# A change to a kernel

A Trainium2 kernel in Tile for eight cores. Each change is traced through the code before it is run; then its result is given, and at the end why.

## The inputs

From the reference program:

~~~python
D_MODEL = 1024
BATCH = 1
SEQ = 2048
DEPTH = 1
GRID_W = 64
HEAD_DIM = 64
ATTN_WIDTH = D_MODEL // 2
N_HEADS = ATTN_WIDTH // HEAD_DIM
N_KV_HEADS = max(1, N_HEADS // 4)
KV_WIDTH = N_KV_HEADS * HEAD_DIM
CONV_CH = D_MODEL - ATTN_WIDTH
CONV_GROUPS = 8
CONV_GROUP_DIM = CONV_CH // CONV_GROUPS
MIX_WIDTH = ATTN_WIDTH + CONV_CH
IN_COLS = ATTN_WIDTH + 2 * KV_WIDTH + 2 * CONV_CH
CONV_WIDTH = 31
FFN_CONV_WIDTH = 3
D_FF = (11 * D_MODEL // 4 + 127) // 128 * 128
ROPE_THETA = 10000.0
ROPE_FREQS = HEAD_DIM // 4
Q_BLOCK = 128
EPS = 1e-6
ALPHA = (2.0 * DEPTH) ** 0.25
BETA = (8.0 * DEPTH) ** -0.25
kernel_name = "hybrid_attn_conformer_convffn_deepnorm_adaln"
_first_inputs = setup_float32
_narrow_inputs = setup_float32
~~~

The reference program's inputs, by name, type and shape, before any split over the cores:

~~~text
x: bfloat16 [1, 2048, 1024]
c: bfloat16 [1, 1024]
w_ada: bfloat16 [1, 1024, 6144]
b_ada: bfloat16 [1, 6144]
w_in: bfloat16 [1, 1024, 1792]
q_norm_g: bfloat16 [1, 64]
k_norm_g: bfloat16 [1, 64]
conv_dw_w: bfloat16 [1, 31, 512]
conv_dw_b: bfloat16 [1, 512]
conv_ln_g: bfloat16 [1, 512]
conv_ln_b: bfloat16 [1, 512]
w_conv_pw2: bfloat16 [1, 512, 512]
attn_out_g: bfloat16 [1, 8, 64]
conv_out_g: bfloat16 [1, 8, 64]
w_o: bfloat16 [1, 1024, 1024]
ln1_g: bfloat16 [1, 1024]
ln1_b: bfloat16 [1, 1024]
w_up: bfloat16 [1, 1024, 5632]
ffn_dw_w: bfloat16 [1, 3, 5632]
ffn_dw_b: bfloat16 [1, 5632]
w_down: bfloat16 [1, 2816, 1024]
ln2_g: bfloat16 [1, 1024]
ln2_b: bfloat16 [1, 1024]
~~~

## The kernel

This version passes the check below.

~~~python
from contextlib import ExitStack
import numpy as np
import concourse.bass as bass
import concourse.tile as tile
from concourse import libnrt, mybir
f32 = mybir.dt.float32
f32r = mybir.dt.float32r
bf = mybir.dt.bfloat16
AF = mybir.ActivationFunctionType
ALU = mybir.AluOpType
AX = mybir.AxisListType
PSUM = bass.MemoryType.PSUM
G8 = [list(range(8))]
EPS = 1e-6
ALPHA = 2.0 ** 0.25
def input_shard_spec():
    eight = ("core_a", "core_b", "hbm")
    return {"c": (None, eight), "w_ada": (None, eight, None)}
def _tables():
    s = 2048
    inv = (10000.0 ** (-np.arange(16, dtype=np.float32) / np.float32(16))).astype(np.float32)
    t = np.arange(s)
    ar = (t // 64).astype(np.float32)[:, None] * inv
    ac = (t % 64).astype(np.float32)[:, None] * inv
    ang = np.concatenate([ar, ar, ac, ac], 1)
    ang = np.concatenate([ang, ang], 1).T
    cs = np.stack([np.cos(ang), np.sin(ang)], 1).astype(np.float32)
    rt = np.zeros((128, 128), np.float32)
    for b in range(0, 128, 32):
        for d in range(16):
            rt[b + 16 + d, b + d] = -1.0
            rt[b + d, b + 16 + d] = 1.0
    bo = np.zeros((128, 128), np.float32)
    bo[:64, :64] = 1 / 64
    bo[64:, 64:] = 1 / 64
    mk = np.ones((8, 128, 2), np.float32)
    mk[0, :, 0] = 0
    mk[7, :, 1] = 0
    id32 = np.tile(np.eye(32, dtype=np.float32), (4, 1))
    neg = np.zeros((128, 2), np.float32)
    neg[64, 0] = neg[0, 1] = -1.0
    consts = np.concatenate([np.eye(128, dtype=np.float32), rt, bo, id32, neg], 1)
    return np.ascontiguousarray(cs), np.ascontiguousarray(consts), mk
def weave(main, side, lo=0, hi=None):
    n = len(main) if hi is None else hi
    done = 0
    for i, step in enumerate(main):
        step()
        want = len(side) if i >= n - 1 else max(0, (i + 1 - lo)) * len(side) // max(1, n - lo)
        while done < want:
            side[done]()
            done += 1
    for k in range(done, len(side)):
        side[k]()
def kernel(tc, ins, outs):
    nc = tc.nc
    out = outs[0]
    PE, DVE, ACT, POOL, SP = nc.tensor, nc.vector, nc.scalar, nc.gpsimd, nc.sync
    pid = nc.partition_id()
    cs_np, const_np, mk_np = _tables()
    cs_d = nc.inline_tensor(cs_np)
    const_d = nc.inline_tensor(const_np)
    mk_d = nc.inline_tensor(mk_np)
    x = ins["x"][0]
    w_in = ins["w_in"][0].rearrange("(k p) n -> p k n", p=128)
    es = ExitStack()
    pool = lambda name, **kw: es.enter_context(tc.tile_pool(name=name, **kw))
    P = pool("pers", bufs=1)
    WU = pool("wup", bufs=3)
    W = pool("work", bufs=2)
    DR = es.enter_context(tc.tile_pool(name="dram", bufs=1, space=bass.MemoryType.DRAM))
    PS = ExitStack()
    ps = PS.enter_context(tc.tile_pool(name="ps1", bufs=1, space=PSUM))
    T = lambda shape, dt, name: P.tile(shape, dt, name=name)
    ring = {"b": ["s0", "s1"], "m": ["m0", "m1"], "x": ["x0"], "pv": ["pv"], "g": ["x0", "pv", "s0", "s1"]}
    def pt_(kind, name, shape, dt=f32):
        tag = ring[kind].pop(0)
        ring[kind].append(tag)
        return ps.tile(list(shape), dt, name=name, tag=tag, bufs=1)
    def pb(name, shape=(128, 512), dt=f32):
        return pt_("b", name, shape, dt)
    def px(name, shape=(128, 512), dt=f32):
        return pt_("x", name, shape, dt)
    MAN = ExitStack()
    MAN.enter_context(tc.manual_schedule(engines={mybir.EngineType.PE, mybir.EngineType.DVE, mybir.EngineType.Activation,
                                                  mybir.EngineType.Pool, mybir.EngineType.SP}))
    E1 = ExitStack()
    e1 = E1.enter_context(tc.tile_pool(name="e1", bufs=1, side="right"))
    E0 = ExitStack()
    e0 = E0.enter_context(tc.tile_pool(name="e0", bufs=1, side="right"))
    AT = ExitStack()
    at = AT.enter_context(tc.tile_pool(name="at", bufs=1))
    A_ = lambda shape, dt, name: at.tile(shape, dt, name=name)
    cc_t = T([128, 1], bf, "c_sb")
    SP.dma_start(out=cc_t[:], in_=ins["c"].rearrange("o p -> p o"))
    xo = T([128, 2, 1024], bf, "xo")
    wada = e0.tile([128, 2048], bf, name="wada")
    for t in range(2):
        SP.dma_start(out=xo[:, t, :], in_=x[bass.ds(pid * 256 + t * 128, 128), :])
    SP.dma_start(out=wada[:], in_=ins["w_ada"][0][:, 0:2048])
    cf = T([128, 418], f32r, "cf")
    POOL.dma_start(out=cf[:], in_=const_d[:, :])
    ident, rotT, bones, id32 = cf[:, 0:128], cf[:, 128:256], cf[:, 256:384], cf[:, 384:416]
    rows1 = e1.tile([128, 128], bf, name="rows1")
    off = {"b_ada": 0, "q_norm_g": 48, "k_norm_g": 49}
    SP.dma_start(out=rows1[0:48, :], in_=ins["b_ada"][0].rearrange("(r p) -> r p", p=128))
    wkv = e1.tile([128, 8, 256], bf, name="wkv")
    SP.dma_start(out=wkv[:], in_=w_in[:, :, 512:768])
    wqb = e1.tile([128, 8, 512], bf, name="wqb")
    SP.dma_start(out=wqb[:, 0:4, :], in_=w_in[:, 0:4, 0:512])
    xh = e1.tile([32, 1024], bf, name="xh")
    SP.dma_start(out=xh[0:16, :], in_=x[bass.ds(((pid + 7) % 8) * 256 + 240, 16), :])
    SP.dma_start(out=xh[16:32, :], in_=x[bass.ds(((pid + 1) % 8) * 256, 16), :])
    mk = T([128, 2], f32, "mk")
    SP.dma_start(out=mk[:], in_=mk_d[bass.ds(pid, 1), :, :].rearrange("o p f -> (o p) f"))
    ACT.preload_act_table_set("natural_log_exp_and_others")
    epst = T([128, 1], f32, "epst")
    DVE.memset(epst[:], EPS)
    onet = T([128, 1], f32, "onet")
    DVE.memset(onet[:], 1.0)
    nhalf = T([128, 8], f32, "nhalf")
    POOL.memset(nhalf[:], -0.5)
    EG = T([128, 10, 16], bf, "EG")
    POOL.memset(EG[:], 0.0)
    ones512b = T([128, 128], bf, "ones512b")
    DVE.memset(ones512b[:], 1 / 512)
    vown = A_([128, 2, 2, 65], bf, "vown")
    DVE.memset(vown[:, :, :, 64:65], 1.0)
    mpad = A_([128, 2, 4, 65], f32r, "mpad")
    DVE.memset(mpad[:].bitcast(f32), 0.0)
    mB = A_([128, 2, 4], f32r, "mB")
    se = T([128, 1], f32, "se")
    DVE.tensor_scalar(se[:], cc_t[:], -43.0, None, op0=ALU.max)
    ACT.activation(se[:], se[:], AF.Exp, scale=-1.0)
    for n in ("q_norm_g", "k_norm_g"):
        for kv in range(2):
            ACT.dma_start(out=rows1[off[n]:off[n] + 1, kv * 64:kv * 64 + 64], in_=ins[n][0:1, :])
    cdw = e1.tile([31, 512], bf, name="cdw")
    ACT.dma_start(out=cdw[:], in_=ins["conv_dw_w"][0])
    DVE.tensor_scalar(se[:], se[:], 1.0, None, op0=ALU.add)
    sr = T([128, 1], f32, "sr")
    DVE.reciprocal(sr[:], se[:])
    sc = T([128, 1], f32, "sc")
    DVE.tensor_tensor(sc[:], cc_t[:], sr[:], op=ALU.mult)
    shl = T([128, 2], bf, "shl")
    DVE.tensor_copy(shl[:, 0:1], sc[:])
    DVE.tensor_tensor(shl[:, 1:2], sc[:], shl[:, 0:1], op=ALU.subtract)
    KA = A_([128, 8, 256], f32r, "KA")
    KB = A_([128, 8, 256], f32r, "KB")
    qa = A_([128, 4, 256], f32r, "qa")
    qb = A_([128, 4, 256], f32r, "qb")
    POOL.memset(qa[64:128].bitcast(f32), 0.0)
    POOL.memset(qb[0:64].bitcast(f32), 0.0)
    def stats_a(st, rows=128):
        mv = W.tile([128, 2], f32, name="mv", bufs=3)
        DVE.bn_aggr(mv[0:rows, :], st[0:rows, :, :].rearrange("p a b -> p (a b)"))
        ve = W.tile([128, 1], f32, name="ve", bufs=3)
        rs = W.tile([128, 1], f32, name="rs", bufs=3)
        DVE.tensor_scalar(ve[0:rows, :], mv[0:rows, 1:2], EPS, None, op0=ALU.add)
        POOL.tensor_tensor(rs[0:rows, :], ve[0:rows, :], nhalf[0:rows, 0:1], op=ALU.pow)
        return mv, rs
    def stats_b(mv, rs, rows=128):
        nb = W.tile([128, 1], f32, name="nb", bufs=3)
        DVE.scalar_tensor_tensor(nb[0:rows, :], mv[0:rows, 0:1], -1.0, rs[0:rows, :], op0=ALU.mult, op1=ALU.mult)
        return nb
    def bn(st, src, h, rows=128):
        DVE.bn_stats(st[0:rows, h, :], src[:, h * 512:h * 512 + 512])
    new_st = lambda: W.tile([128, 2, 6], f32, name="st6", bufs=3)
    mod = T([128, 48], f32, "mod")
    mod1 = T([128, 16], f32, "mod1")
    nrow1 = 84
    vec = T([128, nrow1], f32, "vec")
    identb = T([128, 128], bf, "identb")
    def mod_mm(lo, hi, wsrc):
        n = hi - lo
        pm = (pb if lo == 0 else px)("pmod")
        for m in range(n):
            PE.matmul(pm[:, 2 * m:2 * m + 2], lhsT=wsrc[:, m * 128:m * 128 + 128], rhs=shl[:], start=True, stop=True)
        part = T([128, n], f32, f"part{lo}")
        DVE.tensor_reduce(part[:], pm[:, 0:2 * n].rearrange("p (m t) -> p m t", t=2), axis=AX.X, op=ALU.add)
        return part
    def mod_gather(lo, hi, part):
        allp = T([128, 8, hi - lo], f32, f"allp{lo}")
        with tc.collective(replica_groups=G8, shared_outs=[allp[:]], sems=1) as cc:
            cc.remote_dma_broadcast_einops(allp[:], part[:], remote_sem=cc.sems[0], repeat="R p f -> S p R f")
            cc.wait_inc(cc.sems[0], 16, acquire=[allp[:]])
        return allp
    def mod_sum(lo, hi, allp):
        DVE.tensor_reduce(mod[:, lo:hi], allp[:].rearrange("p r m -> p m r"), axis=AX.X, op=ALU.add)
        DVE.tensor_tensor(mod[:, lo:hi], mod[:, lo:hi], vec[:, lo:hi], op=ALU.add)
    xn = e0.tile([128, 2, 1024], f32r, name="xn")
    st0, st1 = new_st(), new_st()
    bn(st0, xo[:, 0, :], 0)
    bn(st0, xo[:, 0, :], 1)
    m0 = stats_a(st0)
    bn(st1, xo[:, 1, :], 0)
    nb0 = stats_b(*m0)
    ACT.activation(xn[:, 0, :], xo[:, 0, :], AF.Identity, bias=nb0[:], scale=m0[1][:])
    bn(st1, xo[:, 1, :], 1)
    m1_ = stats_a(st1)
    part0 = mod_mm(0, 16, wada)
    wglu = e1.tile([128, 8, 1024], bf, name="wglu")
    nb1 = stats_b(*m1_)
    ACT.activation(xn[:, 1, :], xo[:, 1, :], AF.Identity, bias=nb1[:], scale=m1_[1][:])
    DVE.tensor_copy(identb[:], ident.bitcast(f32))
    allp0 = mod_gather(0, 16, part0)
    ptm = [pt_("m", "ptr", [128, 4, 256]) for _ in range(2)]
    def x_tr(t):
        for d in range(8):
            PE.transpose(ptm[d // 4][:, d % 4, t * 128:128 + t * 128].bitcast(f32r), xn[:, t, d * 128:d * 128 + 128], ident)
    x_tr(0)
    pv = pb("pvec", (128, 128), bf)
    PE.transpose(pv[:, 0:50], rows1[0:50, :], identb[0:50, 0:50])
    x_tr(1)
    wqk = e1.tile([128, 8, 640], f32r, name="wqk")
    def cast(eng, kh, kv):
        for k in range(kh * 4, kh * 4 + 4, 2):
            eng.tensor_copy(wqk[:, k:k + 2, 0:512].rearrange("p k (j c) -> p k j c", c=128)[:, :, :, kv * 64:kv * 64 + 64],
                            wqb[:, k:k + 2, kv * 256:kv * 256 + 256].rearrange("p k (j d) -> p k j d", d=64))
    DVE.tensor_copy(wqk[:, :, 512:640], wkv[:, :, 0:128])
    DVE.tensor_copy(vec[:, 0:50], pv[:, 0:50])
    cast(POOL, 0, 0)
    cast(POOL, 0, 1)
    mod_sum(0, 16, allp0)
    DVE.tensor_scalar(mod1[:, 0:8], mod[:, 8:16], 1.0, None, op0=ALU.add)
    for t_ in (wqb, wglu):
        DVE.tensor_copy(t_[:, 4, t_.shape[2] - 1:t_.shape[2]], mod[:, 0:1])
    for kh in (1,):
        SP.dma_start(out=wqb[:, kh * 4:kh * 4 + 4, :], in_=w_in[:, kh * 4:kh * 4 + 4, 0:512])
    cs = A_([128, 2, 256], f32, "cs")
    SP.dma_start(out=cs[:], in_=cs_d[:, :, bass.ds(pid * 256, 256)])
    SP.dma_start(out=wglu[:, :, 512:1024], in_=w_in[:, :, 1280:1792])
    o = 64
    for n in ("conv_dw_b", "conv_ln_g", "conv_ln_b"):
        off[n] = o
        for r in range(2):
            SP.dma_start(
                out=rows1[o + 2 * r:o + 2 * r + 2, :].rearrange("u (c i) -> u c i", i=64),
                in_=ins[n][0].rearrange("(u c r i) -> r u c i", u=2, c=2, r=2)[r])
        o += 4
    off["attn_out_g"] = o
    for kv in range(2):
        SP.dma_start(out=rows1[o:o + 4, kv * 64:kv * 64 + 64], in_=ins["attn_out_g"][0, kv * 4:kv * 4 + 4, :])
    o += 4
    off["conv_out_g"] = o
    SP.dma_start(out=rows1[o:o + 4, :], in_=ins["conv_out_g"][0].rearrange("(r k) d -> r (k d)", k=2))
    nrow1 = 84
    u32 = e1.tile([128, 8, 256], f32r, name="u32")
    u16 = e1.tile([128, 8, 288], bf, name="u16")
    pqk = pb("pq")
    for i, d in enumerate((0, 4, 1, 5, 2, 6, 3, 7)):
        pt = ptm[d // 4][:, d % 4, :]
        if d < 4:
            ACT.activation(u32[:, d, :], pt, AF.Identity, bias=mod[:, d:d + 1], scale=mod1[:, d:d + 1])
        else:
            DVE.tensor_scalar(u32[:, d, :], pt, mod1[:, d:d + 1], mod[:, d:d + 1], op0=ALU.mult, op1=ALU.add)
        PE.matmul(pqk[:, 0:256], lhsT=wqk[:, d, 512:640], rhs=u32[:, d, :], start=i == 0, stop=i == 7)
    E0.close()
    QW = ExitStack()
    qw = QW.enter_context(tc.tile_pool(name="qw", bufs=1, side="right"))
    xhn = e1.tile([32, 1024], bf, name="xhn")
    kown = A_([128, 256], f32r, "kown")
    VA = A_([128, 8, 2, 2, 65], bf, "VA")
    def qk_a(pq, n, gname):
        sq = qw.tile([128, 512], f32r, name="sq", bufs=2)
        qg = qw.tile([128, 512], f32r, name="qg", bufs=2)
        ACT.activation(sq[:, 0:n], pq[:, 0:n], AF.Square)
        og = off[gname]
        if n == 256:
            DVE.tensor_scalar(qg[:, 0:n], pq[:, 0:n], vec[:, og:og + 1], None, op0=ALU.mult)
        else:
            ACT.activation(qg[:, 0:n], pq[:, 0:n], AF.Copy, scale=vec[:, og:og + 1])
        return sq, qg
    def qk_p(sq, qg, n):
        pms = pb("pms")
        PE.matmul(pms[:, 0:n], lhsT=bones, rhs=sq[:, 0:n], start=True, stop=True)
        pr = pb("prot")
        PE.matmul(pr[:, 0:n], lhsT=rotT, rhs=qg[:, 0:n], start=True, stop=True)
        return qg, pms, pr
    def qk_b(qg, pms, pr, n, last=False):
        lg = qw.tile([128, 512], f32, name="lg", bufs=1)
        ACT.activation(lg[:, 0:n], pms[:, 0:n], AF.Ln, bias=epst[:])
        ACT.activation(lg[:, 0:n], lg[:, 0:n], AF.Exp, scale=-0.5)
        if last:
            ACT.preload_act_table_set("exp_and_others")
        nt = n // 256
        v3 = lambda ap: ap[:, 0:n].rearrange("p (j t) -> p j t", t=256)
        cosb = cs[:, 0:1, :].to_broadcast([128, nt, 256])
        sinb = cs[:, 1:2, :].to_broadcast([128, nt, 256])
        t1 = qw.tile([128, 512], f32, name="t1", bufs=1)
        t2 = qw.tile([128, 512], f32, name="t2", bufs=1)
        (DVE if n == 256 else POOL).tensor_tensor(v3(t1), v3(qg[:].bitcast(f32)), cosb, op=ALU.mult)
        DVE.tensor_tensor(v3(t2), v3(pr), sinb, op=ALU.mult)
        DVE.tensor_tensor(t2[:, 0:n], t2[:, 0:n], t1[:, 0:n], op=ALU.add)
        return t2, lg
    def q_mm(pq, jj, ks, js=(0, 1)):
        for k in ks:
            for j in js:
                PE.matmul(pq[:, j * 256:j * 256 + 256], lhsT=wqk[:, k, (jj * 2 + j) * 128:(jj * 2 + j) * 128 + 128],
                          rhs=u32[:, k, :], start=k == 0 and j == js[0], stop=k == 7, skip_group_check=True)
    def q_fin(jj, t2, lg):
        for q, lo in ((qa, 0), (qb, 64)):
            h = slice(lo, lo + 64)
            DVE.tensor_tensor(q[h, jj * 2:jj * 2 + 2, :].rearrange("p j t -> p (j t)"), t2[h, :], lg[h, :], op=ALU.mult)
    hT = A_([128, 4, 288], bf, "hT")
    sgs, pgs, pas = {}, {}, {}
    def glu_g(g):
        pgs[g] = pt_("g", "pgg", [128, 512])
        for k in range(8):
            c0 = 512 + g * 128
            PE.matmul(pgs[g][:, 0:288], lhsT=wglu[:, k, c0:c0 + 128], rhs=u16[:, k, :], start=k == 0, stop=k == 7)
    def glu_t(g):
        sgs[g] = qw.tile([128, 288], f32, name="sg", bufs=2)
        ACT.activation(sgs[g][:], pgs[g][:, 0:288], AF.Tanh, scale=0.5)
    def glu_a(g):
        pas[g] = pt_("g", "pga", [128, 512])
        for k in range(8):
            PE.matmul(pas[g][:, 0:288], lhsT=wglu[:, k, g * 128:g * 128 + 128], rhs=u16[:, k, :], start=k == 0, stop=k == 7)
    def glu_h(g):
        DVE.scalar_tensor_tensor(hT[:, g, :], sgs[g][:], 1.0, pas[g][:, 0:288], op0=ALU.add, op1=ALU.mult)
    sth = new_st()
    bn(sth, xh[:], 0, 32)
    bn(sth, xh[:], 1, 32)
    mh, rh = stats_a(sth, 32)
    sq, qg = qk_a(pqk, 256, "k_norm_g")
    cast(POOL, 1, 0)
    cast(POOL, 1, 1)
    pq0 = pt_("m", "pq0", [128, 512])
    ks_ = qk_p(sq, qg, 256)
    DVE.tensor_scalar(xhn[:], xh[:], mh[0:32, 0:1], rh[0:32, :], op0=ALU.subtract, op1=ALU.mult)
    q_mm(pq0, 0, range(4))
    t2, lg = qk_b(*ks_, 256)
    DVE.tensor_tensor(kown[:], t2[:, 0:256], lg[:, 0:256], op=ALU.mult)
    for c in range(2):
        DVE.tensor_copy(u16[:, 4 * c:4 * c + 4, 16:272], u32[:, 4 * c:4 * c + 4, :].bitcast(f32))
    zb = lambda lo, c: cf[lo:lo + 64, c:c + 1].bitcast(f32).unsqueeze(2).to_broadcast([64, 8, 256])
    ACT.copy(KA[64:128, :, :], zb(64, 416))
    id64b = T([128, 64], bf, "id64b")
    DVE.tensor_tensor(id64b[:], identb[:, 0:64], identb[:, 64:128], op=ALU.add)
    onesb = T([128, 128], bf, "onesb")
    DVE.memset(onesb[:], 1.0)
    dgw = A_([128, 4, 31, 64], bf, "dgw")
    def dg(g, lo, hi):
        POOL.tensor_tensor(dgw[:, g, lo:hi], id64b[:].unsqueeze(1).to_broadcast([128, hi - lo, 64]),
                           cw[:, g, lo:hi].unsqueeze(2).to_broadcast([128, hi - lo, 64]), op=ALU.mult)
    with tc.collective(replica_groups=G8, shared_outs=[KA[0:64, :, :], KB[64:128, :, :], VA[:]], sems=2) as cc:
        cc.remote_dma_broadcast_einops(KA[0:64, :, :], kown[0:64, :], remote_sem=cc.sems[0], repeat="R p f -> S p R f")
        cc.remote_dma_broadcast_einops(KB[64:128, :, :], kown[64:128, :], remote_sem=cc.sems[0],
                                       repeat="R p f -> S p R f")
        q_mm(pq0, 0, range(4, 8))
        ph = pb("phalo", (128, 8, 32), bf)
        for d in range(8):
            PE.transpose(ph[:, d, :], xhn[:, d * 128:d * 128 + 128], identb[0:32, 0:32])
        ht = qw.tile([128, 8, 32], bf, name="ht", tag="ht", bufs=1)
        b3 = lambda ap: ap.unsqueeze(2).to_broadcast([128, 8, 32])
        DVE.tensor_tensor(ht[:], ph[:], b3(mod1[:, 0:8]), op=ALU.mult)
        DVE.tensor_tensor(ht[:], ht[:], b3(mod[:, 0:8]), op=ALU.add)
        DVE.tensor_copy(wglu[:, 0, 0:1], ht[:, 0, 0:1])
        SP.dma_start(out=wglu[:, :, 0:256], in_=w_in[:, :, 768:1024])
        SP.dma_start(out=wglu[:, :, 256:512], in_=w_in[:, :, 1024:1280])
        DVE.tensor_scalar(u16[:, :, 0:16], ht[:, :, 0:16], mk[:, 0:1], None, op0=ALU.mult)
        DVE.tensor_scalar(u16[:, :, 272:288], ht[:, :, 16:32], mk[:, 1:2], None, op0=ALU.mult)
        sq0, qg0 = qk_a(pq0, 512, "q_norm_g")
        pvv = pt_("b", "pvv", [128, 2, 2, 64])
        for t in range(2):
            for k in range(8):
                PE.matmul(pvv[:, t], lhsT=u16[:, k, 16 + t * 128:144 + t * 128], rhs=wkv[:, k, 128:256], start=k == 0, stop=k == 7)
        DVE.tensor_copy(vown[:, :, :, 0:64], pvv[:])
        cc.remote_dma_broadcast_einops(VA[:].rearrange("p r a b c -> p r (a b c)"),
                                       vown[:].rearrange("p a b c -> p (a b c)"),
                                       remote_sem=cc.sems[1], repeat="R p f -> S p R f")
        pv2 = pt_("pv", "pvec2", [128, 5, 128], bf)
        pv4 = pb("pvec3", (128, 128), bf)
        PE.transpose(pv4[:, 0:nrow1 - 64], rows1[64:nrow1, :], identb[64:nrow1, 64:nrow1])
        for g in range(4):
            PE.transpose(pv2[:, g, 0:31], cdw[:, g * 128:g * 128 + 128], identb[0:31, 0:31])
        cw = A_([128, 4, 31], bf, "cw")
        DVE.tensor_scalar(cw[:], pv2[:, 0:4, 0:31], 0.5, None, op0=ALU.mult)
        DVE.tensor_copy(vec[:, 64:nrow1], pv4[:, 0:nrow1 - 64])
        vech = T([128, 8], f32, "vech")
        DVE.tensor_scalar(vech[:], vec[:, off["conv_ln_g"]:off["conv_ln_g"] + 8], 0.5, None, op0=ALU.mult)
        glu_g(0)
        ACT.copy(KB[0:64, :, :], zb(0, 417))
        p0 = qk_p(sq0, qg0, 512)
        pq1 = pt_("m", "pq1", [128, 512])
        q_mm(pq1, 1, range(8), (0, 1))
        glu_g(1)
        t2, lg = qk_b(*p0, 512)
        q_fin(0, t2, lg)
        sq1, qg1 = qk_a(pq1, 512, "q_norm_g")
        p1 = qk_p(sq1, qg1, 512)
        t2, lg = qk_b(*p1, 512, True)
        glu_t(0)
        glu_t(1)
        dg(0, 0, 16)
        cc.wait_inc(cc.sems[0], 32, acquire=[KA[0:64, :, :], KB[64:128, :, :]])
        cc.wait_inc(cc.sems[1], 16, acquire=[VA[:]])
    fin1 = lambda: q_fin(1, t2, lg)
    wup = ins["w_up"][0].rearrange("(k p) n -> p k n", p=128)
    def load_wu(ch):
        wt = (wu2 if 3 <= ch < 6 or ch > 8 else WU).tile([128, 8, 2, 256], bf, name="wu", tag="wu", bufs=3)
        if ch < 3:
            POOL.tensor_copy(wt[:, 0, :, 0:1], VA[:, 0, 0, 0, 0:1].unsqueeze(1).to_broadcast([128, 2, 1]))
        for vg in range(2):
            SP.dma_start(out=wt[:, :, vg, :], in_=wup[:, :, vg * 2816 + ch * 256:vg * 2816 + ch * 256 + 256])
        return wt
    wadb = wqb[:].rearrange("p k n -> p (k n)")
    POOL.tensor_copy(wadb[:, 0:1], VA[:, 0, 0, 0, 0:1])
    SP.dma_start(out=wadb, in_=ins["w_ada"][0][:, 2048:6144])
    wts = [load_wu(ch) for ch in range(3)]
    dg(0, 16, 31)
    for g in range(1, 4):
        dg(g, 0, 31)
    mixT = T([128, 8, 256], bf, "mixT")
    def smax(qt, jp):
        qs = slice(qt * 128, qt * 128 + 128)
        js = slice(jp * 2, jp * 2 + 2)
        m4 = W.tile([128, 2, 2, 4], f32, name="m4")
        def step(ji, ch):
            j = jp * 2 + ji
            mx = pt_("m", "mx", [128, 2, 512])
            PE.matmul(mx[:, 0, :], lhsT=qa[0:64, j, qs],
                      rhs=KA[0:64, ch * 2:ch * 2 + 2, :].rearrange("p r t -> p (r t)"), start=True, stop=True)
            PE.matmul(mx[:, 1, :], lhsT=qb[64:128, j, qs],
                      rhs=KB[64:128, ch * 2:ch * 2 + 2, :].rearrange("p r t -> p (r t)"), start=True, stop=True)
            DVE.tensor_reduce(m4[:, ji, :, ch], mx[:], axis=AX.X, op=ALU.max)
            if ji == 1 and ch == 3:
                DVE.tensor_reduce(mpad[:, qt, js, 64], m4[:, :, 0, :], axis=AX.X, op=ALU.max)
                DVE.tensor_reduce(mB[:, qt, js], m4[:, :, 1, :], axis=AX.X, op=ALU.max)
        def rows():
            pmx = pt_("m" if qt == 1 and jp == 0 else "x", "pmx", (128, 4, 128))
            for ji in range(2):
                PE.matmul(pmx[0:65, ji, :], lhsT=mpad[:, qt, jp * 2 + ji, :], rhs=ident, start=True, stop=True)
            for ji in range(2):
                PE.matmul(pmx[0:1, 2 + ji, :], lhsT=mB[:, qt, jp * 2 + ji:jp * 2 + ji + 1], rhs=ident, start=True, stop=True)
            ACT.copy(qa[64:65, js, qs], pmx[64:65, 0:2, :])
            ACT.copy(qb[0:1, js, qs], pmx[0:1, 2:4, :])
        return [lambda a=a, b=b: step(a, b) for a in range(2) for b in range(4)], rows
    S0, R0 = smax(0, 0)
    S1, R1 = smax(0, 1)
    S2, R2 = smax(1, 0)
    S3, R3 = smax(1, 1)
    S0[0]()
    glu_a(0)
    S0[1]()
    fin1()
    glu_h(0)
    glu_g(2)
    S0[2]()
    glu_t(2)
    glu_a(1)
    S0[3]()
    glu_h(1)
    glu_g(3)
    S0[4]()
    glu_t(3)
    glu_a(2)
    S0[5]()
    glu_h(2)
    glu_a(3)
    S0[6]()
    S0[7]()
    part1 = mod_mm(16, 48, wadb)
    allp1 = mod_gather(16, 48, part1)
    R0()
    glu_h(3)
    MAN.close()
    QW.close()
    E1.close()
    E2 = ExitStack()
    e2 = E2.enter_context(tc.tile_pool(name="e2", bufs=1, side="right"))
    E3 = ExitStack()
    e3 = E3.enter_context(tc.tile_pool(name="e3", bufs=1, side="right"))
    wpw = e3.tile([128, 4, 512], bf, name="wpw")
    for c in range(2):
        for r in range(2):
            SP.dma_start(out=wpw[64 * c:64 * c + 64, 2 * r:2 * r + 2, :],
                         in_=ins["w_conv_pw2"][0].rearrange("(u c r i) n -> c r i u n", u=2, c=2, r=2)[c, r])
    wo = e2.tile([128, 8, 1024], bf, name="wo")
    wo_d = ins["w_o"][0]
    SP.dma_start(out=wo[:, 4:8, :], in_=wo_d[512:1024, :].rearrange("(k p) n -> p k n", p=128))
    for kv in range(2):
        SP.dma_start(out=wo[kv * 64:kv * 64 + 64, 0:4, :],
                     in_=wo_d[kv * 256:kv * 256 + 256, :].rearrange("(j d) n -> d j n", d=64))
    hc = e3.tile([128, 4, 256], bf, name="hc")
    pc = []
    def conv_begin():
        cm = pt_("m", "pcm", [128, 2, 512])
        ring["m"].pop()
        pc.extend(cm[:, r, :].rearrange("p (u t) -> p u t", u=2) for r in range(2))
    def conv_end():
        for r in range(2):
            for u in range(2):
                q = 2 * r + u
                o_ = off["conv_dw_b"] + q
                if r:
                    DVE.tensor_scalar(hc[:, q, :], pc[r][:, u, :], vec[:, o_:o_ + 1], None, op0=ALU.add)
                else:
                    ACT.activation(hc[:, q, :], pc[r][:, u, :], AF.Identity, bias=vec[:, o_:o_ + 1])
        ring["m"] = ["m0", "m1"]
    def taps(u, lo, hi):
        for t in range(lo, hi):
            for c in range(2):
                for r in range(2):
                    PE.matmul(pc[r][64 * c:64 * c + 64, u, :], lhsT=dgw[64 * r:64 * r + 64, 2 * u + c, t, :],
                              rhs=hT[64 * r:64 * r + 64, 2 * u + c, 1 + t:257 + t], start=t == 0, stop=t == 30,
                              tile_position=(64 * r, 64 * c))
    cuts = [0, 4, 8, 12, 16, 20, 24, 28, 31]
    conv = [conv_begin] + [lambda u=u, i=i: taps(u, cuts[i], cuts[i + 1]) for u in range(2) for i in range(8)]
    def gates():
        mod_sum(16, 48, allp1)
        DVE.tensor_scalar(mod1[:, 8:16], mod[:, 32:40], 1.0, None, op0=ALU.add)
        gcol = T([128, 2, 8], f32r, "gcol")
        DVE.tensor_copy(gcol[:, 0, :], mod[:, 16:24])
        DVE.tensor_copy(gcol[:, 1, :], mod[:, 40:48])
        pgt = px("pgt", (16, 128))
        PE.transpose(pgt[:].bitcast(f32r), gcol[:].rearrange("p a b -> p (a b)"), ident)
        grow = T([16, 128], bf, "grow")
        ACT.copy(grow[:], pgt[:])
        gdram = DR.tile([16, 128], bf, name="gdram")
        SP.dma_start(out=gdram[:], in_=grow[:])
        SP.dma_start(out=gate[:].rearrange("p a b -> p (a b)"),
                     in_=gdram[:].rearrange("a b -> (a b)").partition_broadcast(128))
    gate = T([128, 2, 1024], bf, "gate")
    gb = e2.tile([128, 4, 1024], bf, name="gb")
    rows2 = e3.tile([88, 2, 128], bf, name="rows2")
    wd0 = e2.tile([128, 11, 1024], bf, name="wd0")
    wdd = ins["w_down"][0].rearrange("(k p) n -> p k n", p=128)
    def late_loads():
        for i, n in enumerate(("ln1_g", "ln1_b", "ln2_g", "ln2_b")):
            SP.dma_start(out=gb[:, i, :], in_=ins[n][0].partition_broadcast(128))
        SP.dma_start(out=rows2[0:44, 0, :], in_=ins["ffn_dw_b"][0].rearrange("(r p) -> r p", p=128))
        for i, (a, b) in enumerate([(44, 0), (0, 1), (44, 1)]):
            SP.dma_start(out=rows2[a:a + 44, b, :], in_=ins["ffn_dw_w"][0, i, :].rearrange("(r p) -> r p", p=128))
        SP.dma_start(out=wd0[:], in_=wdd[:, 0:11, :])
    cen = e3.tile([128, 4, 256], bf, name="cen")
    csq = e3.tile([128, 4, 256], bf, name="csq")
    hs = e3.tile([128, 4, 256], bf, name="hs")
    V = {}
    def c_mean():
        V["mu"] = px("pmu")
        for g in range(4):
            PE.matmul(V["mu"][:, 0:256], lhsT=ones512b[:], rhs=hc[:, g, :], start=g == 0, stop=g == 3)
    def c_cen(g):
        DVE.tensor_tensor(cen[:, g, :], hc[:, g, :], V["mu"][:, 0:256], op=ALU.subtract)
        ACT.activation(csq[:, g, :], cen[:, g, :], AF.Square)
    def c_var():
        pva = px("pva", (128, 2))
        for t in range(2):
            for g in range(4):
                PE.matmul(pva[:, t:t + 1], lhsT=csq[:, g, t * 128:t * 128 + 128], rhs=ones512b[:, 0:1], start=g == 0, stop=g == 3)
        va = e3.tile([128, 2], f32, name="va")
        DVE.tensor_scalar(va[:], pva[:], EPS, None, op0=ALU.add)
        V["vr"] = e3.tile([128, 2], f32, name="vr")
        POOL.tensor_tensor(V["vr"][:], va[:], nhalf[:, 0:2], op=ALU.pow)
    def c_bc():
        V["rs"] = prs = px("prs", (128, 256))
        for t in range(2):
            dg = e3.tile([128, 128], bf, name="dgt", bufs=2)
            DVE.tensor_scalar(dg[:], identb[:], V["vr"][:, t:t + 1], None, op0=ALU.mult)
            PE.matmul(prs[:, t * 128:t * 128 + 128], lhsT=onesb[:], rhs=dg[:], start=True, stop=True)
        V["rsb"] = e3.tile([128, 256], bf, name="rsb")
        ACT.copy(V["rsb"][:], prs[:])
    def c_norm(g):
        cn = e3.tile([128, 256], bf, name="cn", bufs=2)
        POOL.tensor_tensor(cn[:], cen[:, g, :], V["rsb"][:], op=ALU.mult)
        hn = e3.tile([128, 256], bf, name="hn", bufs=2)
        og, ob = off["conv_ln_g"] + g, off["conv_ln_b"] + g
        ACT.activation(hn[:], cn[:], AF.Identity, scale=vec[:, og:og + 1], bias=vec[:, ob:ob + 1])
        sg = e3.tile([128, 256], f32, name="sgc", bufs=2)
        ACT.activation(sg[:], cn[:], AF.Tanh, scale=vech[:, g:g + 1], bias=vech[:, 4 + g:5 + g])
        V[g] = (hn, sg)
    def c_silu(g):
        hn, sg = V[g]
        DVE.scalar_tensor_tensor(hs[:, g, :], sg[:], 1.0, hn[:], op0=ALU.add, op1=ALU.mult)
    conv_ln = [c_mean] + [lambda g=g: c_cen(g) for g in range(4)] + [c_var, lambda: None, c_bc, lambda: c_norm(0), lambda: c_norm(1),
               lambda: (c_silu(0), c_norm(2)), lambda: (c_silu(1), c_norm(3)), lambda: (c_silu(2), c_silu(3))]
    def pw_a(t):
        V["pw"] = pw = px("ppw")
        for k in range(4):
            PE.matmul(pw[:], lhsT=hs[:, k, t * 128:t * 128 + 128], rhs=wpw[:, k, :], start=k == 0, stop=k == 3)
        V["yw"] = yw = e3.tile([128, 512], f32, name="yw")
        V["sq"] = sq = e3.tile([128, 512], f32, name="sqw")
        ACT.activation(sq[:], pw[:], AF.Square)
        ACT.copy(yw[:], pw[:])
    def pw_b(t):
        ss = e3.tile([128, 8], f32, name="wss")
        DVE.tensor_reduce(ss[:], V["sq"][:].rearrange("p (g d) -> p g d", d=64), axis=AX.X, op=ALU.add)
        DVE.tensor_scalar(ss[:], ss[:], 1 / 64, 4 * EPS, op0=ALU.mult, op1=ALU.add)
        V["wr"] = wr = e3.tile([128, 8], f32, name="wrr")
        POOL.tensor_tensor(wr[:], ss[:], nhalf[:], op=ALU.pow)
    def pw_c(t):
        V["yn"] = yn = e3.tile([128, 512], bf, name="yn")
        DVE.tensor_tensor(yn[:].rearrange("p (g d) -> p g d", d=64), V["yw"][:].rearrange("p (g d) -> p g d", d=64),
                          V["wr"][:].unsqueeze(2).to_broadcast([128, 8, 64]), op=ALU.mult)
    def pw_d(t):
        ptt = px("pty", (128, 4, 128), bf)
        for g in range(4):
            PE.transpose(ptt[:, g, :], V["yn"][:, g * 128:g * 128 + 128], identb[:])
        for g in range(4):
            og = off["conv_out_g"] + g
            ACT.activation(mixT[:, 4 + g, t * 128:t * 128 + 128], ptt[:, g, :], AF.Copy, scale=vec[:, og:og + 1])
    conv_pw = []
    for t in range(2):
        conv_pw += [lambda t=t: pw_a(t), lambda t=t: pw_b(t), lambda: None, lambda t=t: pw_c(t), lambda t=t: pw_d(t)]
    LAG = 3
    def attend(qt, jp):
        qs = slice(qt * 128, qt * 128 + 128)
        js = slice(jp * 2, jp * 2 + 2)
        po = pt_("pv", "po", [128, 2, 2, 65], f32)
        pts = {}
        D = {}
        def step(kt):
            if kt < 16:
                pst = pb("pst")
                for kv, (KK, qq) in enumerate(((KA, qa), (KB, qb))):
                    PE.matmul(pst[:, kv * 256:kv * 256 + 256], lhsT=KK[:, kt // 2, (kt % 2) * 128:(kt % 2) * 128 + 128],
                              rhs=qq[:, js, qs], start=True, stop=True)
                pt = W.tile([128, 2, 2, 128], bf, name="pT", tag="pT", bufs=6)
                ACT.activation(pt[:].rearrange("p a b c -> p (a b c)"), pst[:], AF.Exp, scale=0.125)
                pts[kt] = pt
            if kt >= LAG:
                k2 = kt - LAG
                pt = pts.pop(k2)
                for kv in range(2):
                    for ji in range(2):
                        PE.matmul(po[:, kv, ji, :], lhsT=pt[:, kv, ji, :], rhs=VA[:, k2 // 2, k2 % 2, kv, :],
                                  start=(k2 == 0 and kv == 0 and ji == 0), stop=(k2 == 15 and kv == 1 and ji == 1),
                                  skip_group_check=True)
        def fa():
            D["osb"] = osb = W.tile([128, 2, 2, 65], f32, name="osb")
            ACT.copy(osb[:], po[:])
            D["sq"] = sq = W.tile([128, 2, 2, 65], f32, name="osq")
            ACT.activation(sq[:], osb[:], AF.Square)
        def fb():
            sq = D["sq"]
            ss = W.tile([128, 2, 2], f32, name="oss")
            DVE.tensor_reduce(ss[:], sq[:, :, :, 0:64], axis=AX.X, op=ALU.add)
            l2 = W.tile([128, 2, 2], f32, name="ol2")
            DVE.tensor_scalar(l2[:], sq[:, :, :, 64], EPS, None, op0=ALU.mult)
            DVE.scalar_tensor_tensor(ss[:], ss[:], 1 / 64, l2[:], op0=ALU.mult, op1=ALU.add)
            D["rr"] = rr = W.tile([128, 2, 2], f32, name="orr")
            POOL.tensor_tensor(rr[:].rearrange("p a b -> p (a b)"), ss[:].rearrange("p a b -> p (a b)"), nhalf[:, 0:4],
                               op=ALU.pow)
        def fc():
            ot = W.tile([128, 2, 2, 64], bf, name="ot")
            DVE.tensor_tensor(ot[:].rearrange("p j v d -> p v j d"), D["osb"][:, :, :, 0:64],
                              D["rr"][:].unsqueeze(3).to_broadcast([128, 2, 2, 64]), op=ALU.mult)
            ptt = pt_("b" if qt and jp else "x", "ptt", (128, 2, 128), bf)
            for ji in range(2):
                PE.transpose(ptt[:, ji, :], ot[:, ji, :, :].rearrange("p v d -> p (v d)"), identb[:])
            for ji in range(2):
                og = off["attn_out_g"] + jp * 2 + ji
                ACT.activation(mixT[:, jp * 2 + ji, qs], ptt[:, ji, :], AF.Copy, scale=vec[:, og:og + 1])
        return [lambda kt=kt: step(kt) for kt in range(16 + LAG)], [fa, fb, lambda: None, fc]
    x1 = T([128, 2, 1024], bf, "x1")
    u2 = T([128, 8, 259], bf, "u2")
    def res_ln(psum, resid, gi, dst, ga):
        R = {}
        y = W.tile([128, 1024], f32, name="y", bufs=1)
        xb = W.tile([128, 1024], bf, name="xb", bufs=1)
        st = new_st()
        H = lambda h: slice(h * 512, h * 512 + 512)
        def half(h):
            DVE.tensor_tensor(y[:, H(h)], psum[h][:], gate[:, ga, H(h)], op=ALU.mult)
            DVE.scalar_tensor_tensor(y[:, H(h)], resid[:, H(h)], ALPHA, y[:, H(h)], op0=ALU.mult, op1=ALU.add)
            DVE.bn_stats(st[:, h, :], y[:, H(h)])
        def stats():
            R["m"] = stats_a(st)
        def norm():
            mv, rs = R["m"]
            nb = stats_b(mv, rs)
            ACT.activation(xb[:, H(0)], y[:, H(0)], AF.Identity, bias=nb[:], scale=rs[:])
            DVE.tensor_scalar(xb[:, H(1)], y[:, H(1)], mv[:, 0:1], rs[:], op0=ALU.subtract, op1=ALU.mult)
        def aff(h):
            DVE.tensor_tensor(xb[:, H(h)], xb[:, H(h)], gb[:, gi, H(h)], op=ALU.mult)
            DVE.tensor_tensor(dst[h][:], xb[:, H(h)], gb[:, gi + 1, H(h)], op=ALU.add)
        return half, stats, norm, aff
    def post(qt):
        qs = slice(qt * 128, qt * 128 + 128)
        pwt = pt_("m", "pwo", [128, 2, 512])
        pw = [pwt[:, h, :] for h in range(2)]
        half, stats, norm, aff = res_ln(pw, xo[:, qt, :], 0, [x1[:, qt, 0:512], x1[:, qt, 512:1024]], 0)
        R = {}
        def mm(n, ks):
            for k in ks:
                PE.matmul(pw[n][:], lhsT=mixT[:, k, qs], rhs=wo[:, k, n * 512:n * 512 + 512], start=k == 4, stop=k == 3)
        def aff_bn(h):
            aff(h)
            if h == 1:
                R["st"] = new_st()
            bn(R["st"], x1[:, qt, :], h)
        def st2():
            R["m"] = stats_a(R["st"])
        def norm2():
            mv, rs = R["m"]
            nb = stats_b(mv, rs)
            R["x2"] = x2 = W.tile([128, 1024], bf, name="x2", bufs=1)
            ACT.activation(x2[:, 0:512], x1[:, qt, 0:512], AF.Identity, bias=nb[:], scale=rs[:])
            DVE.tensor_scalar(x2[:, 512:1024], x1[:, qt, 512:1024], mv[:, 0:1], rs[:], op0=ALU.subtract, op1=ALU.mult)
            R["pt"] = [pt_(k_, "pu2", [128, 4, 128], bf) for k_ in (("x", "pv") if qt else ("b", "x"))]
        def tr(ds):
            for d in ds:
                PE.transpose(R["pt"][d // 4][:, d % 4, :], R["x2"][:, d * 128:d * 128 + 128], identb[:])
            for d in ds:
                dst = u2[:, d, 1 + qt * 128:129 + qt * 128]
                src = R["pt"][d // 4][:, d % 4, :]
                if d >= 4:
                    DVE.tensor_scalar(dst, src, mod1[:, 8 + d:9 + d], mod[:, 24 + d:25 + d], op0=ALU.mult, op1=ALU.add)
                else:
                    ACT.activation(dst, src, AF.Identity, bias=mod[:, 24 + d:25 + d], scale=mod1[:, 8 + d:9 + d])
        if qt:
            pre = [lambda: mm(0, (4, 5, 6, 7, 0, 1)), lambda: mm(1, (4, 5, 6, 7, 0, 1))]
            fin = [lambda: (mm(0, (2, 3)), mm(1, (2, 3))), lambda: half(0), lambda: half(1), stats, norm,
                   lambda: (aff_bn(1), aff_bn(0)), st2, norm2, lambda: tr((4, 5, 6, 7)), lambda: tr((0, 1, 2, 3))]
            return pre, fin
        a = [lambda: mm(0, (4, 5, 6, 7)), lambda: mm(0, (0, 1, 2, 3)), lambda: (half(0), mm(1, (4, 5, 6, 7))),
             lambda: mm(1, (0, 1, 2, 3)), lambda: half(1), stats, norm, lambda: aff_bn(1), lambda: aff_bn(0), st2, norm2]
        b = [lambda: tr((4, 5, 6, 7)), lambda: tr((0, 1, 2, 3))]
        return a, b
    def mix(a, b):
        n = max(len(a), len(b))
        return [f for i in range(n) for f in a[i * len(a) // n:(i + 1) * len(a) // n] + b[i * len(b) // n:(i + 1) * len(b) // n]]
    A0, F0 = attend(0, 0)
    side = mix(conv, S1 + [R1] + S2[:3])
    side.insert(len(side) // 3, gates)
    weave(A0, side)
    conv_end()
    late_loads()
    A1, F1 = attend(0, 1)
    weave(A1, mix(F0 + conv_ln, S2[3:] + [R2] + S3[:3]))
    A2, F2 = attend(1, 0)
    weave(A2, mix(F1 + conv_pw[:5], S3[3:] + [R3]))
    A3, F3 = attend(1, 1)
    a, b = post(0)
    pre, fin = post(1)
    weave(A3, mix(F2 + a[:-3], conv_pw[5:]) + pre)
    def tap(vg, c, i):
        ct, j = vg * 22 + c, (i + 1) % 2
        return fv[:, (i + 1) // 2, j * 44 + ct:j * 44 + ct + 1]
    def conv3(pu, vg, c, n, dst, split):
        t = fs.tile([128, n], f32, name="tc", tag="tc", bufs=4)
        t2 = fs.tile([128, n], f32, name="tc2", tag="tc2", bufs=4)
        if split:
            ACT.activation(t[:], pu[:, 0:n], AF.Identity, bias=tap(vg, c, -1), scale=tap(vg, c, 1))
            DVE.scalar_tensor_tensor(t2[:], pu[:, 1:1 + n], tap(vg, c, 2), t[:], op0=ALU.mult, op1=ALU.add)
            DVE.scalar_tensor_tensor(dst[:, 1:n], pu[:, 0:n - 1], tap(vg, c, 0), t2[:, 1:n], op0=ALU.mult, op1=ALU.add)
            DVE.scalar_tensor_tensor(dst[:, 0:1], pu[:, n + 1:n + 2], tap(vg, c, 0), t2[:, 0:1], op0=ALU.mult, op1=ALU.add)
        else:
            ACT.activation(t[:], pu[:, 0:n], AF.Identity, bias=tap(vg, c, -1), scale=tap(vg, c, 0))
            DVE.scalar_tensor_tensor(t2[:], pu[:, 1:1 + n], tap(vg, c, 1), t[:], op0=ALU.mult, op1=ALU.add)
            DVE.scalar_tensor_tensor(dst[:], pu[:, 2:2 + n], tap(vg, c, 2), t2[:], op0=ALU.mult, op1=ALU.add)
    def unit_a(c, kind):
        wt, s = wts[c // 2], c % 2
        pu = pt_(kind, "pua", [128, 2, 128])
        for vg in (1, 0):
            for k in range(8):
                PE.matmul(pu[:, vg, :], lhsT=wt[:, k, vg, s * 128:s * 128 + 128], rhs=u2[:, k, 1:129], start=k == 0, stop=k == 7)
        return lambda: ACT.copy(hA[:, c], pu[:])
    MAN = ExitStack()
    MAN.enter_context(tc.manual_schedule(engines={mybir.EngineType.PE, mybir.EngineType.DVE, mybir.EngineType.Activation,
                                                  mybir.EngineType.Pool, mybir.EngineType.SP}))
    F3[0]()
    F3[1]()
    a[-3]()
    a[-2]()
    F3[3]()
    a[-1]()
    b[0]()
    fin[0]()
    b[1]()
    fv = T([128, 2, 88], f32, "fv")
    pfv = px("pf", (128, 2, 128), bf)
    for i in range(2):
        PE.transpose(pfv[:, i, 0:88], rows2[:, i, :], identb[0:88, 0:88])
    DVE.tensor_copy(fv[:], pfv[:, :, 0:88])
    E3.close()
    F = ExitStack()
    fs = F.enter_context(tc.tile_pool(name="fs", bufs=1, side="right"))
    act = fs.tile([128, 22, 256], bf, name="act")
    NS = 12
    hA = fs.tile([128, NS, 2, 128], bf, name="hA")
    AT.close()
    lp = F.enter_context(tc.tile_pool(name="late", bufs=1))
    wd1 = lp.tile([128, 11, 1024], bf, name="wd1")
    WU2 = ExitStack()
    wu2 = WU2.enter_context(tc.tile_pool(name="wup2", bufs=3))
    for ch in range(3, 6):
        wts.append(load_wu(ch))
    SP.dma_start(out=wd1[:], in_=wdd[:, 11:22, :])
    evq = []
    nxt = [0]
    def fill(p, e=1):
        for _ in range(p):
            if nxt[0] < NS:
                evq.append(unit_a(nxt[0], "b"))
                nxt[0] += 1
        for _ in range(e):
            if evq and (len(evq) > 1 or nxt[0] >= NS):
                evq.pop(0)()
    for i, f in enumerate(fin):
        if i:
            f()
        else:
            fill(2, 0)
        if i in (0, 2, 3, 4, 5, 6):
            fill(2 if i in (2, 4, 5) else 1, 2)
    ed = T([128, 2, 8], bf, "ed")
    DVE.tensor_copy(ed[:, 0, :], u2[:, :, 1])
    DVE.tensor_copy(ed[:, 1, :], u2[:, :, 256])
    with tc.collective(replica_groups=G8, shared_outs=[EG[:, 1:9, :]], sems=1) as cc:
        cc.remote_dma_broadcast_einops(EG[:, 1:9, :], ed[:].rearrange("p a b -> p (a b)"), remote_sem=cc.sems[0],
                                       repeat="R p f -> S p R f")
        while evq or nxt[0] < NS:
            fill(1, 1)
        cc.wait_inc(cc.sems[0], 16, acquire=[EG[:, 1:9, :]])
    DVE.tensor_copy(u2[:, :, 0], EG[:, bass.ds(pid, 1), 8:16].rearrange("p o f -> p (o f)"))
    DVE.tensor_copy(u2[:, :, 258], EG[:, bass.ds(pid, 1), 8:16].rearrange("p o f -> p (o f)"))
    DVE.tensor_copy(u2[:, :, 257], EG[:, bass.ds(pid + 2, 1), 0:8].rearrange("p o f -> p (o f)"))
    MAN.close()
    PS.close()
    pf = F.enter_context(tc.tile_pool(name="ps2", bufs=1, space=PSUM))
    wds = lambda k: (wd0, wd1)[k // 11][:, k % 11, :]
    nch = NS // 2
    for ch in range(11):
        if ch >= nch:
            wts.append(load_wu(ch))
        wt = wts[ch]
        for s in range(2):
            c = ch * 2 + s
            part = c < NS
            res = []
            for vg in (1, 0):
                pu = pf.tile([128, 512], f32, name="pu", tag="pu", bufs=4)
                if part:
                    PE.matmul(pu[:, 0:128], lhsT=identb[:], rhs=hA[:, c, vg, :], start=True, stop=True)
                o_, lo, hi = (128, 129, 259) if part else (0, 0, 258)
                for k in range(8):
                    PE.matmul(pu[:, o_:258], lhsT=wt[:, k, vg, s * 128:s * 128 + 128], rhs=u2[:, k, lo:hi], start=k == 0, stop=k == 7)
                t3 = fs.tile([128, 256], bf, name="tc3", tag="tc3", bufs=4)
                conv3(pu, vg, c, 256, t3, part)
                res.append(t3)
            ge = fs.tile([128, 256], bf, name="ge", tag="ge", bufs=2)
            ACT.activation(ge[:], res[0][:], AF.Gelu)
            POOL.tensor_tensor(act[:, c, :], ge[:], res[1][:], op=ALU.mult)
    WU2.close()
    cp = F.enter_context(tc.tile_pool(name="cp", bufs=1))
    Cs = [cp.tile([128, 7, 1024], bf, name=f"C{qt}") for qt in range(2)]
    for z in range(14):
        DVE.tensor_scalar(Cs[z // 7][:, z % 7, :], act[:, 21, 130:131].to_broadcast([128, 1024]), 0.0, None, op0=ALU.mult)
    CCS = ExitStack()
    cc = CCS.enter_context(tc.collective(replica_groups=G8, shared_outs=[C[:] for C in Cs], sems=4))
    out4 = out[0].rearrange("(r t p) n -> t p r n", t=2, p=128)
    for qt in range(2):
        pd = []
        for n in range(2):
            pdn = pf.tile([128, 512], f32, name="pd", tag="pd", bufs=4)
            pd.append(pdn)
            for k in range(22):
                PE.matmul(pdn[:], lhsT=act[:, k, qt * 128:qt * 128 + 128], rhs=wds(k)[:, n * 512:n * 512 + 512],
                          start=k == 0, stop=k == 21)
        zo = [fs.tile([128, 512], bf, name=f"zo{h}", tag=f"zo{h}", bufs=2) for h in range(2)]
        half, stats, norm, aff = res_ln(pd, x1[:, qt, :], 2, zo, 1)
        half(0)
        half(1)
        stats()
        norm()
        aff(1)
        aff(0)
        C = Cs[qt]
        for h in (1, 0):
            SP.dma_start(out=out4[qt][:, 0, h * 512:h * 512 + 512], in_=zo[h][:])
        for arm in tc.SwitchCoreId([mybir.EngineType.Pool], n=512):
            r = arm.logical % 8
            base = arm.logical - r
            phys = lambda q: libnrt.PhysicalAddress.from_phys(libnrt.logical_to_physical_core_id(base + q, arm.node_id_4),
                                                              node_id=arm.node_id_4)
            dst = phys(0)
            if r == 0 and qt == 0:
                cc.wait_entry_barrier(synchronizes=[C[:]])
            for h in (1, 0):
                sem = cc.sems[2 * qt + h]
                if r:
                    mask = libnrt.get_dma_mask_from_physical(arm.pa.phys, dst.phys)
                    cc.remote_dma(C[:, r - 1, h * 512:h * 512 + 512], zo[h][:], remote_sem=sem, pid=dst.pnc,
                                  routing_id=dst.rid, dma_engine_mask=mask)
                else:
                    inc = sum(bin(libnrt.get_dma_mask_from_physical(phys(q).phys, dst.phys)).count("1") for q in range(1, 8))
                    cc.wait_inc(sem, inc, acquire=[C[:, :, h * 512:h * 512 + 512]])
        for h in (1, 0):
            SP.dma_start(out=out4[qt][:, 1:8, h * 512:h * 512 + 512], in_=C[:, :, h * 512:h * 512 + 512])
    CCS.close()
    F.close()
    E2.close()
    es.close()
~~~

## The check

Each version is built for the chip and then run in the instruction-level simulator with its race detector on. The run must end, and the outputs must be finite and agree with the reference within bounds. A version can fail by a data race, a semaphore race, a deadlock, NaN or inf, wrong values, a read of memory that it has not written, or a refusal by the build. The simulator fills memory that was never written with NaN and refuses most reads of bytes that still belong to an earlier tile. Tile gives a tile its slot at its first write; tiles of one tag take their slots in the order in which the code first writes them, while other ready work may be reordered; a deadlock over slots is found when the kernel is built.

## Change 1, to the kernel above

~~~diff
--- before.py
+++ after.py
@@ -607,7 +607,8 @@
     def attend(qt, jp):
         qs = slice(qt * 128, qt * 128 + 128)
         js = slice(jp * 2, jp * 2 + 2)
-        po = pt_("pv", "po", [128, 2, 2, 65], f32)
+        pot = pt_("pv", "po", [128, 512], f32)
+        po = pot[:, 0:260].rearrange("p (a b c) -> p a b c", a=2, b=2)
         pts = {}
         D = {}
         def step(kt):
@@ -616,6 +617,8 @@
                 for kv, (KK, qq) in enumerate(((KA, qa), (KB, qb))):
                     PE.matmul(pst[:, kv * 256:kv * 256 + 256], lhsT=KK[:, kt // 2, (kt % 2) * 128:(kt % 2) * 128 + 128],
                               rhs=qq[:, js, qs], start=True, stop=True)
+                if kt >= LAG:
+                    PE.matmul(pot[:, 384:512], lhsT=identb[:], rhs=identb[:], start=True, stop=True, skip_group_check=True)
                 pt = W.tile([128, 2, 2, 128], bf, name="pT", tag="pT", bufs=6)
                 ACT.activation(pt[:].rearrange("p a b c -> p (a b c)"), pst[:], AF.Exp, scale=0.125)
                 pts[kt] = pt
@@ -629,7 +632,7 @@
                                   skip_group_check=True)
         def fa():
             D["osb"] = osb = W.tile([128, 2, 2, 65], f32, name="osb")
-            ACT.copy(osb[:], po[:])
+            ACT.copy(osb[:], po)
             D["sq"] = sq = W.tile([128, 2, 2, 65], f32, name="osq")
             ACT.activation(sq[:], osb[:], AF.Square)
         def fb():
~~~

### Trace

1. Hunks.
 - Hunk 1: `po` becomes a 4-D view of columns 0:260 of a new tile `pot`, [128, 512] f32, tag "pv".
 - Hunk 2: for kt from LAG to 15, an extra matmul writes `pot[:, 384:512]` from `identb`, with `start=True, stop=True, skip_group_check=True`.
 - Hunk 3: `ACT.copy(osb[:], po)` reads the view instead of `po[:]`.

2. Is the new tile shape legal and in space? 512 f32 are 2048 bytes, exactly one PSUM bank. Tag "pv" already carried a [128, 512] f32 tile through `ring["g"]` (`pgg`, `pga`), so the slot does not grow. The view splits 260 into 2 × 2 × 65. `po[:, kv, ji, :]` therefore starts at columns 0, 65, 130 and 195, as before. The shapes in `ACT.copy(osb[:], po)` agree, both [128, 2, 2, 65]. Nothing reads columns 260:512, so the unwritten 260:384 are harmless.

3. Are the operands of the added matmul legal and written? `identb` is a bf16 SBUF tile [128, 128], written by `DVE.tensor_copy(identb[:], ident.bitcast(f32))` long before. The product is 128 × 128 in f32 PSUM, inside one bank. `skip_group_check=True` is passed, as on the PV matmuls, so the group check is skipped here too.

4. Can the earlier first write of `pot` deadlock on the "pv" slot? The first write is now the dummy at kt=3, just ahead of PV k2=0 in that same step. The previous `po` is released by `fa`. For A1 the side list has 17 + 9 = 26 entries, so want after i=0 is 26//19 = 1, and that entry is `fa`. For A2 there are 9 + 6 = 15 entries, so `fa` comes after i=1 (30//19 = 1). For A3 there are 12 + 5 + 2 = 19, so `fa` comes after i=0. Each is written before kt=3, so the slot order has no cycle.

5. What does the dummy do to the accumulation in columns 0:260? The PV matmul carries `start=(k2 == 0 and kv == 0 and ji == 0)`, so each of the four column blocks depends on the bank's written-bits for all later k2. The Trainium skill, on the PSUM page, states that a first_mm matmul clears the bits over the whole 2 KiB bank on the quadrants it writes, whichever bytes it touches; the data stays. The dummy writes 128 partitions, so all four quadrants are cleared, columns 0:260 included.

6. Trips by hand.
 - kt=0..2: no dummy and no PV.
 - kt=3: the dummy clears the bits, then k2=0 starts: (0,0) clears again and overwrites; (0,1), (1,0) and (1,1) find clear bits and overwrite. This is correct, and the bits of 0:260 are now set.
 - kt=4: the dummy clears them; k2=1 has start False, finds clear bits and overwrites. The k2=0 sum is lost.
 - kt=9: the dummy clears, and k2=6 overwrites what k2=5 left.
 - kt=15: the dummy clears, and k2=12 overwrites.
 - kt=16, 17, 18: `if kt < 16` is false, so there is no dummy; k2=13, 14, 15 accumulate.
 
 The final `po` is the sum over k2=12..15: 512 of the 2048 keys, those of ranks 6 and 7.

7. Could the scheduler move the dummies ahead of every PV and hide this? These steps run after the first `MAN.close()`, so Tile orders them. The Tile description gives two TensorE instructions on one bank queue order. The four-block start of k2=0 rests on the same order, since only (0,0) clears and the others must come after it. Matmuls complete in program order per the skill's TensorE page. The dummy at kt=4 thus stays between k2=0 and k2=1.

8. Does the later normalisation cancel the loss? Column 64 of each block is the denominator and comes from the same 512 keys. `fb` forms ss/64 + EPS·l², and `fc` scales by its power -0.5, which removes a common scale only. A weighted mean of V over a quarter of the keys points elsewhere than the mean over all of them, so `mixT[:, 0:4]` changes, and through `wo` and `gate` so does x1.

9. Is there a race or NaN? All writers of the bank are on PE, and the only reader is `fa`'s ACT copy, which reads the tile after the last PV, with Tile supplying the wait. The values stay finite: the exponentials are shifted by a maximum over all keys. The denominator over fewer keys may be smaller, but `fb` does not divide by it.

10. Weighing: build, slots, operands and ordering close. The one fault is the bank-wide clear at kt=4..15, met in all four `attend` calls. It raises no error and leaves finite attention results over a quarter of the keys. The forecast is wrong values at the comparison; the remaining doubt is how loose the bounds are.

Verdict before the run: it gives wrong values (chance of passing: 4 in 100).

### Result

The version produced NaN or inf.

~~~text
concourse.bass_interp.WorkerFailure: Worker process crashed during simulation: 1 (exit code 1), 2 (exit code 1), 3 (exit code 1), 4 (exit code 1), 5 (exit code 1), 6 (exit code 1), 7 (exit code 1), 8 (exit code 1)
Worker 1 raised bass_rust.NonfiniteError: orr_1204 has 4864 nonfinite elements, 14.84375%
(The other workers' errors are in this exception's `raised`, and on stderr.)
~~~

## Trying a fix

Steps 5 and 6 find the fault. In `orr_1204`, 4864 nonfinite elements at 14.84375% make 32768, `fc`'s 64-fold broadcast of 512: 76 values. Likely the last four tiles' exponentials are so small there that `ss` underflows to zero and power -0.5 gives infinity, beyond step 9's finite claim.

~~~diff
--- before.py
+++ after.py
@@ -619,5 +619,5 @@
                               rhs=qq[:, js, qs], start=True, stop=True)
                 if kt >= LAG:
-                    PE.matmul(pot[:, 384:512], lhsT=identb[:], rhs=identb[:], start=True, stop=True, skip_group_check=True)
+                    PE.matmul(pot[:, 384:512], lhsT=identb[:], rhs=identb[:], start=kt == LAG, stop=True, skip_group_check=True)
                 pt = W.tile([128, 2, 2, 128], bf, name="pT", tag="pT", bufs=6)
                 ACT.activation(pt[:].rearrange("p a b c -> p (a b c)"), pst[:], AF.Exp, scale=0.125)
~~~

Only the extra matmul at kt=3 now clears the bank, before the first PV matmul. That PV start clears columns 384:512 again, so kt=4 overwrites them and kt=5 to 15 add; the unread diagonal reaches 12. Columns 0:260 keep their bits and all sixteen key tiles. The risk is a moved kt=3 clear or a complaint about the unstarted group, though the PV blocks already rely on the same order and flags. Chance of passing: 93 in 100.

The patched version passed the check.

The pass confirms that the clears at kt=4..15 were the fault; it does not show directly which `oss` entries reached zero. The patch cures it and keeps all thirteen extra matmuls in each `attend` call, giving up only `start=True` on twelve of them. The clear at kt=3 is harmless only while it stays ahead of k2=0's first PV matmul. The patched version was not run on a chip.

## Why change 1 failed

The PSUM page of the Trainium skill decides it: `first_mm` clears bits over the whole bank in the quadrants written. A chip would be harmed too, since the page reports the lost partial sum as measured on trn2, without an error. Before the change, only k2=0's start cleared this bank during a call, and the maximal key's contribution of about 1 to the denominator kept `oss` at roughly `EPS` or more.

The trace in hindsight. Step 9 went wrong: "The values stay finite ... The denominator over fewer keys may be smaller, but `fb` does not divide by it." It stopped at the lack of a division. `op=ALU.pow` with `nhalf`, set by `POOL.memset(nhalf[:], -0.5)`, is a reciprocal square root. The guard term is `EPS` times the squared denominator, so it vanishes with the same keys.

Step 8 shares the slip: the power removes a common scale only while the sum is above zero. Step 6 had shown that the maximal key may be among the discarded 1536, which was enough to ask what happens when all 512 others underflow. The test inputs are not printed, and the q and k norms bound the scores unless their gains are large. NaN or inf was therefore a possible forecast before the run, not a provable one. Step 10 repeats the slip in "leaves finite attention results", so its forecast of wrong values missed.

Steps 5 to 7 hold, and the patched version's pass fits them. Step 4 skipped A0, where `pgg` of g=3 held "pv" and `glu_t(3)` had read it. Step 2 names `pga` wrongly: in the order of the calls only `pgg` of g=1 and g=3 takes "pv", and that is enough for its conclusion on the slot size.

To carry over. When a matmul with `start=True` is added in a bank and quadrant holding an open accumulation, count which partial sums survive, then push that result through each following negative power, checking whether a guard term shrinks with the data.
